# A change to a kernel

A Trainium2 kernel in Tile for eight cores. Each change is traced through the code before it is run; then its result is given, and at the end why.

## The inputs

From the reference program:

~~~python
D_MODEL = 1024
BATCH = 1
SEQ = 256
DEPTH = 2
HEAD_DIM = 64
ATTN_HEADS = 8
ATTN_WIDTH = ATTN_HEADS * HEAD_DIM
GLA_HEADS = 4
GLA_DK = 64
GLA_DV = 128
GLA_K_WIDTH = GLA_HEADS * GLA_DK
GLA_V_WIDTH = GLA_HEADS * GLA_DV
GLA_GATE_RANK = 16
GLA_TAU = 16.0
GLA_CHUNK = 64
MIX_WIDTH = ATTN_WIDTH + GLA_V_WIDTH
IN_WIDTH = 3 * ATTN_WIDTH + 2 * GLA_K_WIDTH + 2 * GLA_V_WIDTH + GLA_GATE_RANK
D_FF = -(-8 * D_MODEL // (3 * 256)) * 256
ROPE_THETA = 500000.0
ROPE_DIM = HEAD_DIM // 4
DILATED_PATTERNS = ((128, 1), (512, 4), (2048, 16))
N_PATTERNS = len(DILATED_PATTERNS)
N_KEYS = DILATED_PATTERNS[0][0] // DILATED_PATTERNS[0][1] + 1
Q_BLOCK = 128
RMS_EPS = 1e-6
kernel_name = "hymba_dilated_gla_hybrid"
F32 = jnp.float32
_drawn_inputs = setup_float32
def setup_float32(seed: int = 0) -> dict:
    key = jax.random.key(0)
    ks = jax.random.split(key, 16)
    L, D = DEPTH, D_MODEL
    def nrm(k, shape, fan_in):
        return jax.random.normal(k, shape, F32) * (fan_in ** -0.5)
    def gain(k, shape):
        return 1.0 + 0.05 * jax.random.normal(k, shape, F32)
    return {
        "x": jax.random.normal(ks[0], (BATCH, SEQ, D), F32),
        "mix_pre_norm": gain(ks[1], (L, D)),
        "mix_post_norm": gain(ks[2], (L, D)),
        "ffn_pre_norm": gain(ks[3], (L, D)),
        "ffn_post_norm": gain(ks[4], (L, D)),
        "w_in": nrm(ks[5], (L, D, IN_WIDTH), D),
        "gla_w_gate_up": nrm(ks[6], (L, GLA_GATE_RANK, GLA_K_WIDTH), GLA_GATE_RANK),
        "gla_b_gate": 0.1 * jax.random.normal(ks[7], (L, GLA_K_WIDTH), F32),
        "gla_out_norm": gain(ks[8], (L, GLA_V_WIDTH)),
        "attn_out_norm": gain(ks[9], (L, ATTN_WIDTH)),
        "w_out": nrm(ks[10], (L, MIX_WIDTH, D), MIX_WIDTH),
        "w_gate": nrm(ks[11], (L, D, D_FF), D),
        "w_up": nrm(ks[12], (L, D, D_FF), D),
        "w_down": nrm(ks[13], (L, D_FF, D), D_FF),
    }
def setup_float32(seed=0):
    import zlib
    import numpy as np
    out = dict(_drawn_inputs(seed))
    spreads = {}
    factors = {}
    for name, (base, spread) in spreads.items():
        noise = np.random.default_rng([zlib.crc32(name.encode()), seed]).standard_normal(out[name].shape)
        drawn = base * np.exp(spread * noise) if base else spread * noise
        out[name] = __import__('jax').numpy.asarray(drawn.astype(out[name].dtype))
    for name, factor in factors.items():
        out[name] = (out[name] * factor).astype(out[name].dtype)
    return out
def setup_inputs():
    return {k: jnp.asarray(v).astype(jnp.bfloat16) for k, v in setup_float32(0).items()}
~~~

## The kernel

This version passes the check below.

~~~python
import numpy as np
import ml_dtypes
import concourse.bass as bass
from concourse import mybir
A = mybir.ActivationFunctionType
O = mybir.AluOpType
BF = mybir.dt.bfloat16
F32 = mybir.dt.float32
CORES = ("core_a", "core_b", "hbm")
PAIRS = ("core_a", "core_b")
EPS = 1e-6
GROUPS = [list(range(8))]
def input_shard_spec():
    return {
        "x": (None, CORES, None),
        "gla_w_gate_up": (None, None, PAIRS),
        "gla_b_gate": (None, PAIRS),
        "gla_out_norm": (None, CORES),
        "attn_out_norm": (None, CORES),
        "w_gate": (None, None, CORES),
        "w_up": (None, None, CORES),
        "w_down": (None, CORES, None),
    }
def _decay_patterns():
    u = np.arange(128)[:, None]
    t = np.arange(128)[None, :]
    def level(half):
        mid = (t // (2 * half)) * 2 * half + half - 1
        return np.where(t > mid, (u > mid) & (u <= t), (u > t) & (u <= mid)) / 16.0
    ref = (t // 8) * 8 + 3
    base = (((u > ref) & (u <= t)).astype(float) - ((u > t) & (u <= ref))) / 16.0
    early, late = (u > t) / 16.0, (u <= t) / 16.0
    return np.concatenate(
        [early, level(8), base, -base, late, level(64), level(32), level(16), level(16)], axis=1
    )
def _block_masks():
    s = np.arange(128)[:, None]
    t = np.arange(128)[None, :]
    eight = (s // 16 == t // 16) & (s % 16 < 8) & (t % 16 >= 8)
    base = (s // 8 == t // 8) & (s <= t)
    return np.concatenate([eight, base], axis=1).astype(float)
def _rope():
    inv = 500000.0 ** (-(np.arange(8) * 2.0) / 16.0)
    ang = np.arange(256)[None, :] * inv[:, None]
    cos, sin = np.ones((64, 256)), np.zeros((64, 256))
    cos[0:8] = cos[8:16] = np.cos(ang)
    sin[0:8], sin[8:16] = np.sin(ang), -np.sin(ang)
    return np.concatenate([np.concatenate([cos / 8, cos]), np.concatenate([sin / 8, sin])], axis=1)
def _attn_mask():
    q = np.arange(256)[:, None]
    k = np.arange(256)[None, :]
    d = q - k
    mult = ((d >= 0) & (d <= 128)).astype(int) + ((d >= 0) & (d % 4 == 0)) + ((d >= 0) & (d % 16 == 0))
    m = np.where(mult > 0, np.log(np.maximum(mult, 1)), -30000.0)
    m = np.concatenate([m[0:128, 0:128], m[128:256, :]], axis=1)
    high = m.astype(ml_dtypes.bfloat16).astype(np.float64)
    return np.concatenate([high, m - high], axis=1)
def _square_consts():
    swap = np.zeros((128, 128))
    for base in (0, 64):
        for i in range(8):
            swap[base + i + 8, base + i] = 1
            swap[base + i, base + i + 8] = 1
    ones_d = np.full((128, 128), 1.0 / 1024)
    ones_h = np.zeros((128, 128))
    ones_h[0:64, 0:64] = 1.0 / 128
    ones_h[64:128, 64:128] = 1.0 / 512
    return np.concatenate([swap, ones_d, ones_h], axis=1)
def kernel(tc, ins, outs):
    nc = tc.nc
    E = mybir.EngineType
    with tc.sbuf_pool(name="const", bufs=1) as cp, tc.sbuf_pool(name="wts", bufs=1) as wp, \
            tc.sbuf_pool(name="work", bufs=2) as sp, tc.psum_pool(name="psum", bufs=7) as pp, \
            tc.psum_pool(name="pmain", bufs=1) as pm, \
            tc.manual_schedule(engines={E.PE, E.Activation, E.DVE}):
        _body(tc, ins, outs[0], cp, wp, sp, pp, pm)
def _body(tc, ins, out, cp, wp, sp, pp, pm):
    nc = tc.nc
    V, S, T, G = nc.vector, nc.scalar, nc.tensor, nc.gpsimd
    sync = mybir.DependencyInfo(mybir.DependencyClass.Sync, mybir.DependencyReason.DATA)
    LNEXP, SILU = "natural_log_exp_and_others", "silu_and_others"
    act = S.activation
    bf = lambda a: np.ascontiguousarray(a).astype(ml_dtypes.bfloat16)
    d_sq = nc.inline_tensor(bf(_square_consts()), name="c_sq")
    d_dec = nc.inline_tensor(bf(_decay_patterns()), name="c_dec")
    d_msk = nc.inline_tensor(bf(_block_masks()), name="c_msk")
    d_rope = nc.inline_tensor(bf(_rope()), name="c_rope")
    d_att = nc.inline_tensor(bf(_attn_mask()), name="c_att")
    def ps(cols=512, name="ps", dt=F32):
        return pp.tile([128, cols], dt, name=name, tag="ps")
    pid = nc.sync.partition_id()
    x_rows = cp.tile([32, 1024], BF, name="x_rows")
    S.dma_start(out=x_rows[:], in_=ins["x"][0, :, :])
    grow = [cp.tile([16, 128], BF, name="grow0"), cp.tile([50, 128], BF, name="grow1")]
    norm_rows = lambda n: ins[n].rearrange("l (k p) -> (l k) p", p=128)
    S.dma_start(out=grow[0][:], in_=norm_rows("mix_pre_norm"))
    sq_c = cp.tile([128, 384], BF, name="sq_c")
    S.dma_start(out=sq_c[:], in_=d_sq[:])
    swap, ones_d, ones_h = (sq_c[:, 128 * i:128 * i + 128] for i in range(3))
    ident = cp.tile([128, 128], BF, name="ident")
    G.memset(ident[:], 1.0)
    G.affine_select(ident[:], ident[:], [[1, 128]], O.is_equal, 0.0, base=0, channel_multiplier=-1)
    ident = ident[:]
    S.preload_act_table_set(LNEXP)
    dec = cp.tile([128, 1152], BF, name="dec")
    msk = cp.tile([128, 2, 128], BF, name="msk")
    rope = cp.tile([128, 2, 256], BF, name="rope")
    att = cp.tile([128, 2, 384], BF, name="att")
    w_in, w_g, w_u, w_d, w_o, w_gu = [], [], [], [], [], []
    def dma(after, **kw):
        i = nc.sync.dma_start(**kw)
        if after is not None:
            tc.add_manual_dep(i.ins, after.ins.name, sync, reason="paced load")
    def load_w_in(l, after):
        w = wp.tile([128, 8, 8, 64], BF, name=f"w_in{l}")
        src = ins["w_in"][l].rearrange("(k p) c -> p k c", p=128)
        gu = cp.tile([81, 64], BF, name=f"w_gu{l}")
        own = pid * 64
        pair = (pid // 2) * 64
        dma(after, out=w[:, :, 5, 0:16], in_=src[:, :, 3072:3088])
        dma(after, out=w[:, :, 4, :], in_=src[:, :, bass.ds(own + 2560, 64)])
        w_in.append(w[:].rearrange("p k a c -> p k (a c)"))
        w_gu.append(gu)
        cols = {0: own, 1: own + 512, 6: pair + 1536, 7: pair + 1792, 2: own + 1024, 3: own + 2048}
        def rest(after, which):
            for c in which:
                dma(after, out=w[:, :, c, :], in_=src[:, :, bass.ds(cols[c], 64)])
                if c == 0:
                    dma(after, out=gu[64:80, :], in_=ins["gla_w_gate_up"][l])
                    dma(after, out=gu[80:81, :], in_=ins["gla_b_gate"][l:l + 1, :])
        return rest
    def load_w_out(l, after, first):
        if first:
            w_o.append(wp.tile([128, 8, 1024], BF, name=f"w_out{l}"))
        r = 0 if first else 4
        for half, base in ((0, 512), (1, 0)):
            dma(after, out=w_o[l][64 * half:64 * half + 64, r:r + 4],
                in_=ins["w_out"][l, base + 64 * r:base + 64 * r + 256, :].rearrange("(r p) d -> p r d", p=64))
    def load_ffn_in(l, after, to, name):
        t = wp.tile([128, 8, 352], BF, name=f"{name}{l}")
        dma(after, out=t[:], in_=ins[name][l].rearrange("(k p) c -> p k c", p=128))
        to.append(t)
    def load_ffn_down(l, after):
        wd = wp.tile([128, 3, 1024], BF, name=f"w_d{l}")
        dma(after, out=wd[:, 0:2, :], in_=ins["w_down"][l, 0:256, :].rearrange("(f p) d -> p f d", p=128))
        dma(after, out=wd[0:96, 2, :], in_=ins["w_down"][l, 256:352, :])
        w_d.append(wd)
    rest_w_in = load_w_in(0, None)
    def load_constants(after):
        rest_w_in(after, (0, 1, 6, 7))
        dma(after, out=rope[:], in_=d_rope[:].rearrange("p (a t) -> p a t", a=2))
        dma(after, out=dec[:], in_=d_dec[:])
        rest_w_in(after, (2, 3))
        dma(after, out=att[:], in_=d_att[:].rearrange("p (a t) -> p a t", a=2))
        dma(after, out=msk[:], in_=d_msk[:].rearrange("p (a t) -> p a t", a=2))
        for i, n in enumerate(("mix_post_norm", "ffn_pre_norm", "ffn_post_norm")):
            dma(after, out=grow[1][16 * i:16 * i + 16, :], in_=norm_rows(n))
        dma(after, out=grow[1][48:50, 0:64], in_=ins["gla_out_norm"][:, :])
        dma(after, out=grow[1][48:50, 64:128], in_=ins["attn_out_norm"][:, :])
    eps = cp.tile([128, 1], F32, name="eps")
    V.memset(eps[:], EPS)
    gscale = cp.tile([128, 1], F32, name="gscale")
    V.memset(gscale[0:64], 0.125)
    V.memset(gscale[64:128], 1.0)
    glow = cp.tile([96, 256], BF, name="glow")
    V.memset(glow[64:96], 1.0)
    warm = cp.tile([128, 640], BF, name="warm")
    V.memset(warm[:], 0.0)
    psm = pm.tile([128, 3, 128], F32, name="psm")
    V.memset(psm[:], 0.0)
    pay = cp.tile([128, 8, 64], BF, name="pay")
    def keep_warm(n, rhs=None):
        junk = ps(512, "junk")
        for _ in range(n):
            r = warm[:, 128:640] if rhs is None else rhs
            T.matmul(junk[:, 0:r.free_size()], warm[:, 0:128], r, start=True, stop=True)
    one = cp.tile([1, 1], F32, name="one")
    V.memset(one[:], 1.0)
    rsx = cp.tile([128, 256], F32, name="rsx")
    G.memset(rsx[64:128], 1.0)
    gains = cp.tile([128, 66], F32, name="gains")
    gg = cp.tile([128, 24], F32, name="gg")
    h = cp.tile([128, 8, 32], F32, name="h")
    px = ps(256, "px", BF)
    for k in range(8):
        T.transpose(px[:, 32 * k:32 * k + 32], x_rows[:, 128 * k:128 * k + 128], ident[0:32, 0:32])
    pg = ps(128, "pg", BF)
    T.transpose(pg[:, 0:16], grow[0][:], ident[0:16, 0:16])
    V.tensor_copy(gains[:, 0:16], pg[:, 0:16])
    def transpose_gains():
        pg = ps(128, "pg", BF)
        T.transpose(pg[:, 0:50], grow[1][:], ident[0:50, 0:50])
        V.tensor_copy(gains[:, 16:66], pg[:, 0:50])
        V.tensor_tensor(gg[:, 0:16], gains[:, 16:32], gains[:, 32:48], O.mult)
        V.tensor_tensor(gg[:, 16:24], gains[:, 48:56], gains[:, 8:16], O.mult)
    def bc(g, lo=0, n=8):
        return g[:, lo:lo + n].unsqueeze(2).to_broadcast([128, n, 32])
    def gain(kind, l, lo=0, n=8):
        return bc(gains, kind * 16 + l * 8 + lo, n)
    def over(rs, n=8):
        return rs[:].unsqueeze(1).to_broadcast([128, n, 32])
    rs_made = []
    def rstd(squares):
        pn = ps(32, "pn")
        for i, (sq, n) in enumerate(squares):
            for k in range(n):
                T.matmul(pn[:], ones_d, sq[:, k, :], start=i == 0 and k == 0,
                         stop=i == len(squares) - 1 and k == n - 1)
        lg = sp.tile([128, 32], F32, name="lg")
        act(lg[:], pn[:], A.Ln, bias=eps[:])
        rs = sp.tile([128, 32], F32, name="rs")
        rs_made.append(act(rs[:], lg[:], A.Exp, scale=-0.5))
        return rs
    def exchange(parts, name, shape, **kw):
        got = [sp.tile(s, p.dtype, name=f"{name}{i}") for i, (p, s) in enumerate(zip(parts, shape))]
        with tc.collective(replica_groups=GROUPS, shared_outs=[g[:] for g in got], sems=len(parts)) as cc:
            incs = []
            for g, p, sem in zip(got, parts, cc.sems):
                incs.append(cc.remote_dma_broadcast_einops(g[:], p[:], remote_sem=sem, **kw))
            for g, sem, inc in zip(got, cc.sems, incs):
                cc.wait_inc(sem, inc, acquire=[g[:]])
        return got
    GATHER = dict(repeat="R p f -> S p R f")
    def gather(parts, squares, early, loads, rs=None):
        ag = [sp.tile([128, 8, 64], BF, name=f"ag{i}") for i in range(4)]
        rsf = sp.tile([128, 8, 32], F32, name="rsf")
        with tc.collective(replica_groups=GROUPS, shared_outs=[a[:] for a in ag] + [rsf[:]], sems=5) as cc:
            for i in range(4):
                inc = cc.remote_dma_broadcast_einops(ag[i][:], parts[i][:], remote_sem=cc.sems[i], **GATHER)
                cc.wait_inc(cc.sems[i], inc, acquire=[ag[i][:]])
            early(ag)
            rs = rstd(squares) if rs is None else rs
            loads(rs_made[-1])
            inc = cc.remote_dma_broadcast_einops(rsf[:], rs[:], remote_sem=cc.sems[4], **GATHER)
            cc.wait_inc(cc.sems[4], inc, acquire=[rsf[:]])
        return ag, rsf[:].rearrange("p r t -> p (r t)")
    def chunk(ag, k):
        return ag[k // 2][:, :, 32 * (k % 2):32 * (k % 2) + 32]
    def proj(out_, w, lo, n, ag, ks=range(8)):
        for k in ks:
            m = T.matmul(out_, w[:, k, lo:lo + n], chunk(ag, k), start=k == 0, stop=k == 7)
        return m
    parts = []
    for i in range(4):
        hn = sp.tile([128, 64], BF, name=f"hn{i}")
        m = V.tensor_tensor(hn[:].rearrange("p (k t) -> p k t", k=2),
                            px[:, 64 * i:64 * i + 64].rearrange("p (k t) -> p k t", k=2), gain(0, 0, 2 * i, 2), O.mult)
        parts.append(hn)
    load_constants(m)
    sq = sp.tile([128, 8, 32], BF, name="sq")
    act(sq[:].rearrange("p k t -> p (k t)"), px[:], A.Square)
    V.tensor_copy(h[:], px[:].rearrange("p (k t) -> p k t", k=8))
    rs0 = rstd([(sq, 8)])
    squares = None
    def post_norm(half, kind, l, both, hg, keep, each=2, dt=BF, update=True):
        pw, mg, own, squares = [], [], [], []
        for i in range(2):
            p = half(i)
            pw.append(p)
            sq = sp.tile([128, 4, 32], BF, name=f"sqh{i}")
            act(sq[:], p, A.Square)
            squares.append((sq, 4))
            g = sp.tile([128, 4, 32], dt, name=f"mg{i}")
            V.tensor_tensor(g[:], p, bc(both, 4 * i, 4), O.mult)
            mg.append(g)
        if update:
            for i in range(2):
                g = sp.tile([128, 4, 32], F32, name=f"m1{i}")
                V.tensor_tensor(g[:], pw[i], gain(kind, l, 4 * i, 4), O.mult)
                own.append(g)
        rs = rstd(squares)
        keep_warm(keep)
        parts = []
        for i in range(0, 8, each):
            a, b = i // 4, i % 4
            t = sp.tile([128, each, 32], mg[0].dtype, name=f"t{i}")
            V.tensor_tensor(t[:], mg[a][:, b:b + each], over(rs, each), O.mult)
            hn = sp.tile([128, 32 * each], BF, name=f"hn{i // each}")
            V.tensor_tensor(hn[:].rearrange("p (k t) -> p k t", k=each), t[:], hg[:, i:i + each], O.add)
            parts.append(hn)
        new = []
        def finish():
            for i in range(2):
                g = own[i]
                V.tensor_tensor(g[:], g[:], over(rs, 4), O.mult)
                V.tensor_tensor(h[:, 4 * i:4 * i + 4], h[:, 4 * i:4 * i + 4], g[:], O.add)
                sq = sp.tile([128, 4, 32], BF, name=f"sqn{i}")
                act(sq[:], h[:, 4 * i:4 * i + 4], A.Square)
                new.append((sq, 4))
        return parts, new, finish
    for l in range(2):
        w = w_in[l]
        psc, pd, pqk = ps(384, "psc"), ps(256, "pd"), ps(256, "pqk")
        def early(ag):
            keep_warm(5)
            for i in range(2 if l else 0):
                T.matmul(psc[:], ident, att[:, i, :], start=i == 0, stop=False, skip_group_check=True)
            proj(pd[0:80, :], w, 256, 80, ag, range(4))
        def loads(m):
            load_w_out(l, m, True)
            load_w_out(l, m, False)
            if l:
                load_ffn_in(l, m, w_g, "w_gate")
        ag, rsf = gather(parts, squares, early, loads, None if l else rs0)
        proj(pqk[:], w, 0, 128, ag, range(4))
        proj(pd[0:80, :], w, 256, 80, ag, range(4, 8))
        proj(pqk[:], w, 0, 128, ag, range(4, 8))
        G.tensor_copy(rsx[0:64], rsf[0:64])
        V.tensor_tensor(glow[64:80, :], pd[64:80, :], rsf[64:80], O.mult)
        t1 = sp.tile([128, 256], BF, name="t1")
        V.tensor_tensor(t1[:], pqk[:], rope[:, 0, :], O.mult)
        t2 = sp.tile([128, 256], BF, name="t2")
        V.tensor_tensor(t2[:], pqk[:], rope[:, 1, :], O.mult)
        pz = ps(128, "pz")
        for j in range(2):
            T.matmul(pz[:, 64 * j:64 * j + 64], glow[64:81, 128 * j:128 * j + 128], w_gu[l][64:81, :],
                     start=True, stop=True)
        ab = sp.tile([128, 128], F32, name="ab")
        act(ab[:], pz[:], A.Abs)
        act(ab[:], ab[:], A.Exp, scale=-1.0)
        act(ab[:], ab[:], A.Ln, bias=1.0)
        gr = sp.tile([64, 256], F32, name="gr")
        V.tensor_tensor(gr[:], pd[0:64, :], rsf[0:64], O.mult)
        gc = sp.tile([64, 256], F32, name="gc")
        zc = sp.tile([128, 128], F32, name="zc")
        V.tensor_scalar(zc[:], pz[:], -160.0, 0.0, O.max, O.min)
        prc = ps(2, "prc")
        for j in range(2):
            T.matmul(prc[:, j:j + 1], rsf[0:1, 128 * j:128 * j + 128], one[:], start=True, stop=True)
        vsc = sp.tile([128, 2, 2], F32, name="vsc")
        pgk = ps(256, "pgk")
        proj(pgk[:], w, 384, 128, ag)
        prq = ps(512, "prq")
        def rope_half(c):
            T.matmul(prq[0:64, 256 * c:256 * c + 256], ident[:, 64 * c:64 * c + 64], t1[:], start=True, stop=False)
            T.matmul(prq[0:64, 256 * c:256 * c + 256], swap[:, 64 * c:64 * c + 64], t2[:], start=False, stop=True)
        rope_half(0)
        la = sp.tile([128, 2, 64], BF, name="la")
        V.tensor_tensor(la[:].rearrange("p j k -> p (j k)"), zc[:], ab[:], O.subtract)
        V.tensor_scalar(gc[:], gr[:], -80.0, None, O.max)
        gqk = sp.tile([128, 2, 256], BF, name="gqk")
        act(gqk[:, 0], pgk[:], A.Copy, scale=gscale[:])
        with tc.high_priority():
            G.tensor_copy(gqk[0:64, 1], gqk[64:128, 0])
            G.tensor_copy(gqk[64:128, 1], gqk[0:64, 0])
        act(vsc[:, :, 0], prc[:], A.Copy)
        act(vsc[:, :, 1], prc[:], A.Square)
        ex = sp.tile([128, 2, 4, 128], BF, name="ex")
        pe = [ps(512, "pe0"), ps(512, "pe1")]
        for j in range(2):
            if j == 0:
                T.matmul(pe[j][0:64, :], la[:, j, :], dec[:, 0:512], start=True, stop=True)
            else:
                T.matmul(pe[j][0:64, 0:128], la[:, j, :], dec[:, 512:640], start=True, stop=True)
                T.matmul(pe[j][0:64, 128:512], la[:, j, :], dec[:, 128:512], start=True, stop=True)
            T.matmul(pe[j][64:128, :], la[:, j, :], dec[:, 640:1152], start=True, stop=True)
            act(ex[:, j].rearrange("p s t -> p (s t)"), pe[j][:], A.Exp)
            if j == 0:
                rope_half(1)
        if l == 0:
            for i in range(2):
                T.matmul(psc[:], ident, att[:, i, :], start=i == 0, stop=False, skip_group_check=True)
            transpose_gains()
        pv = ps(256, "pv")
        proj(pv[:], w, 128, 128, ag, range(4))
        x0 = sp.tile([128, 2, 3, 128], BF, name="x0")
        x1 = sp.tile([128, 2, 3, 128], BF, name="x1")
        def decayed(j):
            t = slice(128 * j, 128 * j + 128)
            V.tensor_tensor(x0[:, j], ex[:, j, 0:3], gqk[:, 0, t].unsqueeze(1).to_broadcast([128, 3, 128]), O.mult)
            V.tensor_tensor(x1[:, j, 0:2], ex[:, j, 0:2], gqk[:, 1, t].unsqueeze(1).to_broadcast([128, 2, 128]), O.mult)
            V.tensor_tensor(x1[:, j, 2], ex[:, j, 3], gqk[:, 1, t], O.mult)
        qk_t = sp.tile([64, 2, 256], BF, name="qk_t")
        V.tensor_tensor(qk_t[:], prq[0:64, :].rearrange("p (c t) -> p c t", c=2),
                        rsf[0:64].unsqueeze(1).to_broadcast([64, 2, 256]), O.mult)
        q_t, k_t = qk_t[:, 0], qk_t[:, 1]
        decayed(0)
        T.matmul(psc[:, 0:128], q_t[:, 0:128], k_t[:, 0:128], start=False, stop=False, skip_group_check=True)
        T.matmul(psc[:, 128:384], q_t[:, 128:256], k_t[:], start=False, stop=True, skip_group_check=True)
        proj(pv[:], w, 128, 128, ag, range(4, 8))
        sig = sp.tile([64, 256], F32, name="sig")
        act(sig[:], gc[:], A.Exp, scale=-1.0)
        act(sig[:], sig[:], A.Ln, bias=1.0)
        vt = sp.tile([128, 256], BF, name="vt")
        act(vt[:], pv[:], A.Copy)
        act(sig[:], sig[:], A.Exp, scale=-1.0)
        mx = sp.tile([128, 2], F32, name="mx")
        V.reduce_max(mx[:, 0:1], psc[:, 0:128], axis=mybir.AxisListType.X, negate=True)
        V.reduce_max(mx[:, 1:2], psc[:, 128:384], axis=mybir.AxisListType.X, negate=True)
        decayed(1)
        keep_warm(2)
        vv = sp.tile([128, 2, 128], BF, name="vv")
        pvt = ps(256, "pvt", BF)
        for j in range(2):
            T.transpose(pvt[:, 128 * j:128 * j + 128], vt[:, 128 * j:128 * j + 128], ident)
        p8 = ps(512, "p8")
        prob = sp.tile([128, 384], BF, name="prob")
        sm = sp.tile([128, 2], F32, name="sm")
        act(prob[:, 0:128], psc[:, 0:128], A.Exp, bias=mx[:, 0:1], accum_out=sm[:, 0:1])
        act(prob[:, 128:384], psc[:, 128:384], A.Exp, bias=mx[:, 1:2], accum_out=sm[:, 1:2])
        rc = sp.tile([128, 2], F32, name="rc")
        V.reciprocal(rc[:], sm[:])
        dg = sp.tile([128, 2, 128], BF, name="dg")
        for i in range(2):
            V.tensor_scalar(dg[:, i], ident, rc[:, i:i + 1], None, O.mult)
        V.tensor_tensor(vv[:].rearrange("p j (a c) -> p j a c", a=2), pvt[:].rearrange("p (j a c) -> p j a c", j=2, a=2),
                        vsc[:].unsqueeze(3).to_broadcast([128, 2, 2, 64]), O.mult)
        am = sp.tile([128, 3, 128], BF, name="am")
        for j in range(2):
            for slot, half in ((0, 64), (1, 32), (2, 16)):
                for a in range(0, 128, 2 * half):
                    T.matmul(psm[a:a + half, j, a + half:a + 2 * half], x0[64:128, j, slot, a:a + half],
                             x1[64:128, j, slot, a + half:a + 2 * half], start=True, stop=True)
            if j:
                T.matmul(psm[:, 2, :], x1[0:64, 0, 0], x0[0:64, 1, 0], start=True, stop=True)
            for s in (1, 2):
                T.matmul(p8[:, 256 * j + 128 * s - 128:256 * j + 128 * s], x1[0:64, j, s], x0[0:64, j, s],
                         start=True, stop=True)
        pt = ps(384, "pt")
        T.matmul(pt[:, 0:128], prob[:, 0:128], dg[:, 0], start=True, stop=True)
        T.matmul(pt[:, 128:256], prob[:, 128:256], dg[:, 1], start=True, stop=True)
        T.matmul(pt[:, 256:384], prob[:, 256:384], dg[:, 1], start=True, stop=True)
        p_t = sp.tile([128, 384], BF, name="p_t")
        act(am[:], psm[:], A.Copy)
        act(p_t[:], pt[:], A.Copy)
        keep_warm(2)
        a8 = sp.tile([128, 2, 2, 128], BF, name="a8")
        for j in range(2):
            V.tensor_tensor(a8[:, j], p8[:, 256 * j:256 * j + 256].rearrange("p (a t) -> p a t", a=2), msk[:], O.mult)
        G.tensor_scalar(gr[:], gr[:], gains[0:64, 64 + l:65 + l], None, O.mult)
        G.tensor_tensor(pay[0:64, :, 32:64], gr[:].rearrange("p (r t) -> p r t", r=8),
                        sig[:].rearrange("p (r t) -> p r t", r=8), O.mult)
        G.tensor_copy(pay[64:128, :, 32:64],
                      gains[64:128, 64 + l:65 + l].unsqueeze(1).to_broadcast([64, 8, 32]))
        for j in range(2):
            po = ps(128, f"po{j}")
            gv = vv[:, j, 64:128]
            T.matmul(po[0:64, :], gv, am[:, j], start=True, stop=False)
            if j == 1:
                T.matmul(po[0:64, :], vv[:, 0, 64:128], am[:, 2], start=False, stop=False)
            for a in range(2):
                T.matmul(po[0:64, :], gv, a8[:, j, a], start=False, stop=a == 1)
            T.matmul(po[64:128, :], vv[:, 0, 0:64], p_t[:, 128 * j:128 * j + 128], start=True, stop=j == 0)
            if j == 1:
                T.matmul(po[64:128, :], vv[:, 1, 0:64], p_t[:, 256:384], start=False, stop=True)
            m = V.tensor_tensor(pay[:, 4 * j:4 * j + 4, 0:32], po[:].rearrange("p (r t) -> p r t", r=4),
                            rsx[:, 128 * j:128 * j + 128].rearrange("p (r t) -> p r t", r=4), O.mult)
        keep_warm(4)
        if l == 0:
            load_ffn_in(l, m, w_g, "w_gate")
        load_ffn_in(l, m, w_u, "w_up")
        if l:
            load_ffn_down(l, m)
        got, = exchange([pay], "got", [[128, 8, 64]], rearrange="R p S f -> S p R f")
        o_sq = sp.tile([128, 8, 32], BF, name="o_sq")
        V.tensor_tensor(o_sq[:], got[:, :, 0:32], got[:, :, 0:32], O.mult)
        og = sp.tile([128, 4, 2, 32], BF, name="og")
        V.tensor_tensor(og[:].rearrange("p a b t -> p (a b) t"), got[:, :, 0:32], got[:, :, 32:64], O.mult)
        hg = sp.tile([128, 8, 32], BF, name="hg")
        V.tensor_tensor(hg[:], h[:], gain(2, l), O.mult)
        pn = ps(128, "pnh")
        for b in range(2):
            T.matmul(pn[0:64, :].rearrange("p (a t) -> p a t", a=4), ones_h[:, 0:64],
                     o_sq[:].rearrange("p (a b) t -> p a b t", b=2)[:, :, b, :], start=b == 0, stop=b == 1)
        for r in range(8):
            T.matmul(pn[64:128, :].rearrange("p (a t) -> p a t", a=4), ones_h[:, 64:128],
                     o_sq[:, r, :].unsqueeze(1).to_broadcast([128, 4, 32]), start=r == 0, stop=r == 7)
        rh = sp.tile([128, 4, 32], F32, name="rh")
        act(rh[:].rearrange("p a t -> p (a t)"), pn[:], A.Ln, bias=eps[:])
        act(rh[:], rh[:], A.Exp, scale=-0.5)
        mixed = sp.tile([128, 4, 2, 32], BF, name="mixed")
        V.tensor_tensor(mixed[:], og[:], rh[:].unsqueeze(2).to_broadcast([128, 4, 2, 32]), O.mult)
        keep_warm(3)
        def w_out_half(i):
            p = ps(128, f"pw{i}")
            for d in range(4):
                c = 128 * (4 * i + d)
                for r in range(8):
                    T.matmul(p[:, 32 * d:32 * d + 32], w_o[l][:, r, c:c + 128], mixed[:, r // 2, r % 2, :],
                             start=r == 0, stop=r == 7)
            return p[:].rearrange("p (k t) -> p k t", k=4)
        parts, squares, finish = post_norm(w_out_half, 1, l, gg[:, 8 * l:8 * l + 8], hg, keep=4)
        state = {}
        def early(ag):
            keep_warm(5, parts[1][:])
            state["g"], state["u"] = ps(256, "pgt"), ps(256, "pup")
            proj(state["g"][:], w_g[l], 0, 128, ag, range(4))
        finish()
        def loads(m):
            if l == 0:
                load_ffn_down(l, m)
                state["rest"] = load_w_in(1, m)
                state["rest"](m, (0, 1, 6, 7))
        ag, rsf = gather(parts, squares, early, loads)
        S.preload_act_table_set(SILU)
        hid = sp.tile([128, 3, 256], BF, name="hid")
        for f, n in ((0, 128), (1, 128), (2, 96)):
            if f == 0:
                pgt, pup = state["g"], state["u"]
                proj(pup[0:n, :], w_u[l], 0, n, ag, range(4))
                proj(pgt[0:n, :], w_g[l], 0, n, ag, range(4, 8))
                proj(pup[0:n, :], w_u[l], 0, n, ag, range(4, 8))
            else:
                pgt, pup = ps(256, "pgt"), ps(256, "pup")
                proj(pgt[0:n, :], w_g[l], 128 * f, n, ag)
                proj(pup[0:n, :], w_u[l], 128 * f, n, ag)
            gt = sp.tile([128, 256], F32, name="gt")
            V.tensor_tensor(gt[0:n], pgt[0:n, :], rsf[0:n], O.mult)
            si = sp.tile([128, 256], F32, name="si")
            act(si[0:n], gt[0:n], A.Silu)
            up = sp.tile([128, 256], F32, name="up")
            V.tensor_tensor(up[0:n], pup[0:n, :], rsf[0:n], O.mult)
            V.tensor_tensor(hid[0:n, f, :], up[0:n], si[0:n], O.mult)
        S.preload_act_table_set(LNEXP)
        hg = sp.tile([128, 8, 32], BF, name="hg")
        if l == 0:
            V.tensor_tensor(hg[:], h[:], gain(0, 1), O.mult)
        parts = [sp.tile([128, 8, 2, 32], BF, name=f"pay2{q}") for q in range(4)]
        pdn = [ps(256, f"pdn{d}") for d in range(4)]
        def down(d, fs):
            for f in fs:
                n = 96 if f == 2 else 128
                T.matmul(pdn[d][:], w_d[l][0:n, f, 128 * d:128 * d + 128], hid[0:n, f, :], start=f == 0, stop=f == 2)
        for d in range(4):
            down(d, (0, 1))
        for d in range(8):
            if d < 4:
                down(d, (2,))
            else:
                pdn.append(ps(256, f"pdn{d}"))
                down(d, (0, 1, 2))
            src = pdn[d][:].rearrange("p (r t) -> p r t", r=8)
            if d % 2:
                act(parts[d // 2][:, :, 1, :], src, A.Copy)
            else:
                V.tensor_copy(parts[d // 2][:, :, 0, :], src)
        parts = [p[:].rearrange("p r k t -> p r (k t)") for p in parts]
        part = exchange(parts, "part", [[128, 8, 64]] * 4, rearrange="R p S f -> S p R f")
        keep_warm(3)
        def sum_half(i):
            pf = ps(128, f"pf{i}")
            for q in range(2):
                for r in range(8):
                    m = T.matmul(pf[:, 64 * q:64 * q + 64], ident, part[2 * i + q][:, r, :], start=r == 0, stop=r == 7)
            if l == 0 and i == 0:
                state["rest"](m, (2, 3))
            return pf[:].rearrange("p (k t) -> p k t", k=4)
        if l == 0:
            parts, squares, finish = post_norm(sum_half, 3, l, gg[:, 16:24], hg, keep=4)
            finish()
        else:
            parts, _, _ = post_norm(sum_half, 3, l, gains[:, 56:64], h, keep=4, each=4, dt=F32, update=False)
    rows = cp.tile([128, 256], BF, name="rows")
    for i in range(2):
        po = ps(256, f"pout{i}", BF)
        for k in range(4):
            p = 64 * i + 32 * (k // 2)
            T.matmul(po[p:p + 32, 128 * (k % 2):128 * (k % 2) + 128], parts[i][:, 32 * k:32 * k + 32], ident,
                     is_transpose=True, start=True, stop=True)
        V.tensor_copy(rows[64 * i:64 * i + 64, :], po[64 * i:64 * i + 64, :])
    fin = cp.tile([128, 8, 256], BF, name="fin")
    halves = [slice(64 * i, 64 * i + 64) for i in range(2)]
    with tc.collective(replica_groups=GROUPS, shared_outs=[fin[p] for p in halves], sems=2) as cc:
        for p, sem in zip(halves, cc.sems):
            inc = cc.remote_dma_broadcast_einops(fin[p], rows[p], remote_sem=sem, **GATHER)
            cc.wait_inc(sem, inc, acquire=[fin[p]])
    dst = out[0].rearrange("(r p) (g d) -> g p r d", p=32, g=4)
    for g in range(4):
        (nc.sync, nc.scalar)[g % 2].dma_start(out=dst[g], in_=fin[32 * g:32 * g + 32])
~~~

## The check

Each version is built for the chip and then run in the instruction-level simulator with its race detector on. The run must end, and the outputs must be finite and agree with the reference within bounds. A version can fail by a data race, a semaphore race, a deadlock, NaN or inf, wrong values, a read of memory that it has not written, or a refusal by the build. The simulator fills memory that was never written with NaN and refuses most reads of bytes that still belong to an earlier tile. Tile gives a tile its slot at its first write; tiles of one tag take their slots in the order in which the code first writes them, while other ready work may be reordered; a deadlock over slots is found when the kernel is built.

## Change 1, to the kernel above

~~~diff
--- before.py
+++ after.py
@@ -88,9 +88,9 @@
     d_att = nc.inline_tensor(bf(_attn_mask()), name="c_att")
     def ps(cols=512, name="ps", dt=F32):
         return pp.tile([128, cols], dt, name=name, tag="ps")
+    x_rows = cp.tile([32, 1024], BF, name="x_rows")
+    nc.sync.dma_start(out=x_rows[:], in_=ins["x"][0, :, :])
     pid = nc.sync.partition_id()
-    x_rows = cp.tile([32, 1024], BF, name="x_rows")
-    S.dma_start(out=x_rows[:], in_=ins["x"][0, :, :])
     grow = [cp.tile([16, 128], BF, name="grow0"), cp.tile([50, 128], BF, name="grow1")]
     norm_rows = lambda n: ins[n].rearrange("l (k p) -> (l k) p", p=128)
     S.dma_start(out=grow[0][:], in_=norm_rows("mix_pre_norm"))
@@ -147,8 +147,9 @@
         w_d.append(wd)
     rest_w_in = load_w_in(0, None)
     def load_constants(after):
-        rest_w_in(after, (0, 1, 6, 7))
+        rest_w_in(after, (0, 1))
         dma(after, out=rope[:], in_=d_rope[:].rearrange("p (a t) -> p a t", a=2))
+        rest_w_in(after, (6, 7))
         dma(after, out=dec[:], in_=d_dec[:])
         rest_w_in(after, (2, 3))
         dma(after, out=att[:], in_=d_att[:].rearrange("p (a t) -> p a t", a=2))
@@ -186,7 +187,7 @@
         T.transpose(px[:, 32 * k:32 * k + 32], x_rows[:, 128 * k:128 * k + 128], ident[0:32, 0:32])
     pg = ps(128, "pg", BF)
     T.transpose(pg[:, 0:16], grow[0][:], ident[0:16, 0:16])
-    V.tensor_copy(gains[:, 0:16], pg[:, 0:16])
+    first_gains = V.tensor_copy(gains[:, 0:16], pg[:, 0:16])
     def transpose_gains():
         pg = ps(128, "pg", BF)
         T.transpose(pg[:, 0:50], grow[1][:], ident[0:50, 0:50])
@@ -243,10 +244,10 @@
     parts = []
     for i in range(4):
         hn = sp.tile([128, 64], BF, name=f"hn{i}")
-        m = V.tensor_tensor(hn[:].rearrange("p (k t) -> p k t", k=2),
-                            px[:, 64 * i:64 * i + 64].rearrange("p (k t) -> p k t", k=2), gain(0, 0, 2 * i, 2), O.mult)
+        V.tensor_tensor(hn[:].rearrange("p (k t) -> p k t", k=2),
+                        px[:, 64 * i:64 * i + 64].rearrange("p (k t) -> p k t", k=2), gain(0, 0, 2 * i, 2), O.mult)
         parts.append(hn)
-    load_constants(m)
+    load_constants(first_gains)
     sq = sp.tile([128, 8, 32], BF, name="sq")
     act(sq[:].rearrange("p k t -> p (k t)"), px[:], A.Square)
     V.tensor_copy(h[:], px[:].rearrange("p (k t) -> p k t", k=8))
@@ -292,25 +293,32 @@
         w = w_in[l]
         psc, pd, pqk = ps(384, "psc"), ps(256, "pd"), ps(256, "pqk")
         def early(ag):
-            keep_warm(5)
+            keep_warm(5 if l else 1)
             for i in range(2 if l else 0):
                 T.matmul(psc[:], ident, att[:, i, :], start=i == 0, stop=False, skip_group_check=True)
-            proj(pd[0:80, :], w, 256, 80, ag, range(4))
+            proj(pd[0:80, :], w, 256, 80, ag, range(4 if l else 8))
         def loads(m):
+            if l:
+                load_w_out(l, m, True)
+                load_w_out(l, m, False)
+                load_ffn_in(l, m, w_g, "w_gate")
+        ag, rsf = gather(parts, squares, early, loads, None if l else rs0)
+        if l:
+            proj(pqk[:], w, 0, 128, ag, range(4))
+            proj(pd[0:80, :], w, 256, 80, ag, range(4, 8))
+            proj(pqk[:], w, 0, 128, ag, range(4, 8))
+        G.tensor_copy(rsx[0:64], rsf[0:64])
+        m = V.tensor_tensor(glow[64:80, :], pd[64:80, :], rsf[64:80], O.mult)
+        if l == 0:
             load_w_out(l, m, True)
             load_w_out(l, m, False)
-            if l:
-                load_ffn_in(l, m, w_g, "w_gate")
-        ag, rsf = gather(parts, squares, early, loads, None if l else rs0)
-        proj(pqk[:], w, 0, 128, ag, range(4))
-        proj(pd[0:80, :], w, 256, 80, ag, range(4, 8))
-        proj(pqk[:], w, 0, 128, ag, range(4, 8))
-        G.tensor_copy(rsx[0:64], rsf[0:64])
-        V.tensor_tensor(glow[64:80, :], pd[64:80, :], rsf[64:80], O.mult)
         t1 = sp.tile([128, 256], BF, name="t1")
-        V.tensor_tensor(t1[:], pqk[:], rope[:, 0, :], O.mult)
         t2 = sp.tile([128, 256], BF, name="t2")
-        V.tensor_tensor(t2[:], pqk[:], rope[:, 1, :], O.mult)
+        def rotate():
+            V.tensor_tensor(t1[:], pqk[:], rope[:, 0, :], O.mult)
+            V.tensor_tensor(t2[:], pqk[:], rope[:, 1, :], O.mult)
+        if l:
+            rotate()
         pz = ps(128, "pz")
         for j in range(2):
             T.matmul(pz[:, 64 * j:64 * j + 64], glow[64:81, 128 * j:128 * j + 128], w_gu[l][64:81, :],
@@ -322,6 +330,9 @@
         gr = sp.tile([64, 256], F32, name="gr")
         V.tensor_tensor(gr[:], pd[0:64, :], rsf[0:64], O.mult)
         gc = sp.tile([64, 256], F32, name="gc")
+        V.tensor_scalar(gc[:], gr[:], -80.0, None, O.max)
+        sig = sp.tile([64, 256], F32, name="sig")
+        act(sig[:], gc[:], A.Exp, scale=-1.0)
         zc = sp.tile([128, 128], F32, name="zc")
         V.tensor_scalar(zc[:], pz[:], -160.0, 0.0, O.max, O.min)
         prc = ps(2, "prc")
@@ -329,6 +340,8 @@
             T.matmul(prc[:, j:j + 1], rsf[0:1, 128 * j:128 * j + 128], one[:], start=True, stop=True)
         vsc = sp.tile([128, 2, 2], F32, name="vsc")
         pgk = ps(256, "pgk")
+        if l == 0:
+            proj(pqk[:], w, 0, 128, ag)
         proj(pgk[:], w, 384, 128, ag)
         prq = ps(512, "prq")
         def rope_half(c):
@@ -337,12 +350,14 @@
         rope_half(0)
         la = sp.tile([128, 2, 64], BF, name="la")
         V.tensor_tensor(la[:].rearrange("p j k -> p (j k)"), zc[:], ab[:], O.subtract)
-        V.tensor_scalar(gc[:], gr[:], -80.0, None, O.max)
+        if l == 0:
+            rotate()
         gqk = sp.tile([128, 2, 256], BF, name="gqk")
         act(gqk[:, 0], pgk[:], A.Copy, scale=gscale[:])
         with tc.high_priority():
             G.tensor_copy(gqk[0:64, 1], gqk[64:128, 0])
             G.tensor_copy(gqk[64:128, 1], gqk[0:64, 0])
+        act(sig[:], sig[:], A.Ln, bias=1.0)
         act(vsc[:, :, 0], prc[:], A.Copy)
         act(vsc[:, :, 1], prc[:], A.Square)
         ex = sp.tile([128, 2, 4, 128], BF, name="ex")
@@ -357,10 +372,7 @@
             act(ex[:, j].rearrange("p s t -> p (s t)"), pe[j][:], A.Exp)
             if j == 0:
                 rope_half(1)
-        if l == 0:
-            for i in range(2):
-                T.matmul(psc[:], ident, att[:, i, :], start=i == 0, stop=False, skip_group_check=True)
-            transpose_gains()
+        act(sig[:], sig[:], A.Exp, scale=-1.0)
         pv = ps(256, "pv")
         proj(pv[:], w, 128, 128, ag, range(4))
         x0 = sp.tile([128, 2, 3, 128], BF, name="x0")
@@ -375,38 +387,21 @@
                         rsf[0:64].unsqueeze(1).to_broadcast([64, 2, 256]), O.mult)
         q_t, k_t = qk_t[:, 0], qk_t[:, 1]
         decayed(0)
+        if l == 0:
+            for i in range(2):
+                T.matmul(psc[:], ident, att[:, i, :], start=i == 0, stop=False, skip_group_check=True)
         T.matmul(psc[:, 0:128], q_t[:, 0:128], k_t[:, 0:128], start=False, stop=False, skip_group_check=True)
         T.matmul(psc[:, 128:384], q_t[:, 128:256], k_t[:], start=False, stop=True, skip_group_check=True)
-        proj(pv[:], w, 128, 128, ag, range(4, 8))
-        sig = sp.tile([64, 256], F32, name="sig")
-        act(sig[:], gc[:], A.Exp, scale=-1.0)
-        act(sig[:], sig[:], A.Ln, bias=1.0)
-        vt = sp.tile([128, 256], BF, name="vt")
-        act(vt[:], pv[:], A.Copy)
-        act(sig[:], sig[:], A.Exp, scale=-1.0)
         mx = sp.tile([128, 2], F32, name="mx")
-        V.reduce_max(mx[:, 0:1], psc[:, 0:128], axis=mybir.AxisListType.X, negate=True)
-        V.reduce_max(mx[:, 1:2], psc[:, 128:384], axis=mybir.AxisListType.X, negate=True)
-        decayed(1)
-        keep_warm(2)
-        vv = sp.tile([128, 2, 128], BF, name="vv")
-        pvt = ps(256, "pvt", BF)
-        for j in range(2):
-            T.transpose(pvt[:, 128 * j:128 * j + 128], vt[:, 128 * j:128 * j + 128], ident)
-        p8 = ps(512, "p8")
         prob = sp.tile([128, 384], BF, name="prob")
         sm = sp.tile([128, 2], F32, name="sm")
-        act(prob[:, 0:128], psc[:, 0:128], A.Exp, bias=mx[:, 0:1], accum_out=sm[:, 0:1])
-        act(prob[:, 128:384], psc[:, 128:384], A.Exp, bias=mx[:, 1:2], accum_out=sm[:, 1:2])
-        rc = sp.tile([128, 2], F32, name="rc")
-        V.reciprocal(rc[:], sm[:])
-        dg = sp.tile([128, 2, 128], BF, name="dg")
-        for i in range(2):
-            V.tensor_scalar(dg[:, i], ident, rc[:, i:i + 1], None, O.mult)
-        V.tensor_tensor(vv[:].rearrange("p j (a c) -> p j a c", a=2), pvt[:].rearrange("p (j a c) -> p j a c", j=2, a=2),
-                        vsc[:].unsqueeze(3).to_broadcast([128, 2, 2, 64]), O.mult)
+        for c, cols in ((0, slice(0, 128)), (1, slice(128, 384))):
+            V.reduce_max(mx[:, c:c + 1], psc[:, cols], axis=mybir.AxisListType.X, negate=True)
+            act(prob[:, cols], psc[:, cols], A.Exp, bias=mx[:, c:c + 1], accum_out=sm[:, c:c + 1])
+        decayed(1)
+        p8 = ps(512, "p8")
         am = sp.tile([128, 3, 128], BF, name="am")
-        for j in range(2):
+        def gla_scores(j):
             for slot, half in ((0, 64), (1, 32), (2, 16)):
                 for a in range(0, 128, 2 * half):
                     T.matmul(psm[a:a + half, j, a + half:a + 2 * half], x0[64:128, j, slot, a:a + half],
@@ -416,6 +411,22 @@
             for s in (1, 2):
                 T.matmul(p8[:, 256 * j + 128 * s - 128:256 * j + 128 * s], x1[0:64, j, s], x0[0:64, j, s],
                          start=True, stop=True)
+        gla_scores(0)
+        proj(pv[:], w, 128, 128, ag, range(4, 8))
+        vt = sp.tile([128, 256], BF, name="vt")
+        act(vt[:], pv[:], A.Copy)
+        gla_scores(1)
+        vv = sp.tile([128, 2, 128], BF, name="vv")
+        pvt = ps(256, "pvt", BF)
+        for j in range(2):
+            T.transpose(pvt[:, 128 * j:128 * j + 128], vt[:, 128 * j:128 * j + 128], ident)
+        if l == 0:
+            transpose_gains()
+        rc = sp.tile([128, 2], F32, name="rc")
+        V.reciprocal(rc[:], sm[:])
+        dg = sp.tile([128, 2, 128], BF, name="dg")
+        for i in range(2):
+            V.tensor_scalar(dg[:, i], ident, rc[:, i:i + 1], None, O.mult)
         pt = ps(384, "pt")
         T.matmul(pt[:, 0:128], prob[:, 0:128], dg[:, 0], start=True, stop=True)
         T.matmul(pt[:, 128:256], prob[:, 128:256], dg[:, 1], start=True, stop=True)
@@ -427,6 +438,9 @@
         a8 = sp.tile([128, 2, 2, 128], BF, name="a8")
         for j in range(2):
             V.tensor_tensor(a8[:, j], p8[:, 256 * j:256 * j + 256].rearrange("p (a t) -> p a t", a=2), msk[:], O.mult)
+            if j == 0:
+                V.tensor_tensor(vv[:].rearrange("p j (a c) -> p j a c", a=2), pvt[:].rearrange("p (j a c) -> p j a c", j=2, a=2),
+                                vsc[:].unsqueeze(3).to_broadcast([128, 2, 2, 64]), O.mult)
         G.tensor_scalar(gr[:], gr[:], gains[0:64, 64 + l:65 + l], None, O.mult)
         G.tensor_tensor(pay[0:64, :, 32:64], gr[:].rearrange("p (r t) -> p r t", r=8),
                         sig[:].rearrange("p (r t) -> p r t", r=8), O.mult)
@@ -468,16 +482,19 @@
         rh = sp.tile([128, 4, 32], F32, name="rh")
         act(rh[:].rearrange("p a t -> p (a t)"), pn[:], A.Ln, bias=eps[:])
         act(rh[:], rh[:], A.Exp, scale=-0.5)
-        mixed = sp.tile([128, 4, 2, 32], BF, name="mixed")
-        V.tensor_tensor(mixed[:], og[:], rh[:].unsqueeze(2).to_broadcast([128, 4, 2, 32]), O.mult)
+        mixed = [sp.tile([128, 2, 2, 32], BF, name=f"mixed{i}") for i in range(2)]
+        for i in range(2):
+            V.tensor_tensor(mixed[i][:], og[:, 2 * i:2 * i + 2],
+                            rh[:, 2 * i:2 * i + 2].unsqueeze(2).to_broadcast([128, 2, 2, 32]), O.mult)
         keep_warm(3)
         def w_out_half(i):
             p = ps(128, f"pw{i}")
-            for d in range(4):
-                c = 128 * (4 * i + d)
-                for r in range(8):
-                    T.matmul(p[:, 32 * d:32 * d + 32], w_o[l][:, r, c:c + 128], mixed[:, r // 2, r % 2, :],
-                             start=r == 0, stop=r == 7)
+            for rs_ in (range(4), range(4, 8)):
+                for d in range(4):
+                    c = 128 * (4 * i + d)
+                    for r in rs_:
+                        T.matmul(p[:, 32 * d:32 * d + 32], w_o[l][:, r, c:c + 128], mixed[r // 4][:, r % 4 // 2, r % 2, :],
+                                 start=r == 0, stop=r == 7, skip_group_check=True)
             return p[:].rearrange("p (k t) -> p k t", k=4)
         parts, squares, finish = post_norm(w_out_half, 1, l, gg[:, 8 * l:8 * l + 8], hg, keep=4)
         state = {}
~~~

### Trace

1. Hunks in order.
 - Prologue: the `x_rows` load moves from the ACT queue to the sync queue, ahead of `partition_id()`.
 - `load_constants`: `rope` is loaded between columns (0, 1) and (6, 7). Its pacing instruction becomes `first_gains`, no longer the last `hn` multiply.
 - Layer head: `keep_warm(1)` and all of `pd` inside `early` for l=0. `load_w_out` for l=0 is paced by the `glow` multiply. `pqk` and `rotate()` move later for l=0.
 - `gc` and the three `sig` activations move earlier.
 - The att-mask matmuls on `psc` (tag "ps") and `transpose_gains` move later for l=0.
 - `reduce_max` and Exp are interleaved. The score matmuls become `gla_scores(j)`, placed around the second half of `pv`. The `vv` multiply moves after `a8[:, 0]`.
 - `mixed` splits into two `[128, 2, 2, 32]` tiles. `w_out_half` runs r in two halves with d inside, with `skip_group_check=True`.

2. Prologue. Could pacing on `first_gains` make a cycle? `first_gains` needs `pg`, which needs `grow[0]` (ACT queue) and `ident` (Pool). PE transposes `px` first, which needs `x_rows`. That load is on sync, issued before any paced load, and waits for nothing. No cycle. `rope` is first read in `rotate()`, long after, and its dependency is tracked by Tile.

3. l=0 `pd`. `proj(pd[0:80, :], w, 256, 80, ag, range(8))` starts at k=0 and stops at k=7. The four `ag` waits precede `early(ag)` in `gather`. The chain is contiguous in one bank. The l=1 path keeps its k split, 0–3 then 4–7, with `pqk` in another tile and so another bank. Complete.

4. Loads for l=0. `loads` does nothing there. `load_w_out(l, m, True)` follows the `glow` multiply, with `m` bound on that line. `w_o[0]` is appended before `w_out_half` reads it, and `m` is rebound in the `po` loop before `load_ffn_in` uses it. Names are in order.

5. Slots of tag "ps" (7). First writes for l=0 run: px, pg, pn, junk, pd, pz, prc (seven), then pqk, pgk, prq, pe0, pe1, pv, psc, p8, pvt, pg, pt, junk, po0, po1.
 - pqk is the eighth. px's readers (`hn`, Square, the `h` copy) all stand earlier.
 - pe1 and pv need slots such as those of pd and pz. Their readers (`glow`, `gr`; Abs, `zc`) stand earlier on DVE and ACT.
 - psc is the fourteenth. prc is read by the two `vsc` activations, before ex[0] on ACT.
 - p8 comes after `rotate()`, which frees pqk, and pvt after `gqk`, which frees pgk. The gains pg comes after `qk_t`, which frees prq.
 For l=1, psc is written early. When pv is first written, at most psc, prq, pe0, pe1, pv, pgk and prc stand, seven. Then p8 takes the one that `gqk` frees. No slot waits on a later instruction of its own engine.

6. `sig` and `gc`. `gr` is written by DVE, `gc` is clipped from it, then Exp, Ln and Exp follow on ACT in that order. The Pool instruction that overwrites `gr` in place stands later, and Tile orders it after the `gc` read. `pay` reads `sig` after the last Exp.

7. Is `gains` read before `transpose_gains` writes columns 16–65? Its first readers for those columns are the Pool lines `gains[0:64, 64 + l:65 + l]` and the `pay` copy, after the new call. `gain(2, l)` and `gg` come later still. Closed by that order.

8. `psc` for l=0. The mask matmul with start covers all 384 columns, then `psc[:, 0:128]` and `psc[:, 128:384]` accumulate with start=False. No other start touches that tile in between. The interleaved ACT and DVE reads share the bank, and Tile serialises them.

9. `gla_scores`. `decayed(0)` and `decayed(1)` both precede it in code, so x0 and x1 are written. Each psm and p8 matmul is a single start/stop, with nothing accumulated, so clearing bits does no harm. `am` still follows both calls. `vv` is written before `po` reads it, and `pvt` is held until then.

10. `mixed` indices. r=0 → mixed[0][:, 0, 0]; r=3 → mixed[0][:, 1, 1]; r=5 → mixed[1][:, 0, 1]; r=7 → mixed[1][:, 1, 1]. These match the former `[:, r // 2, r % 2, :]`. `og[:, 2 * i:2 * i + 2]` matches too. Shapes are legal.

11. `w_out_half` flags. `p = ps(128, ...)` is 128 fp32 columns, 512 bytes, inside one 2 KiB bank. Each output is `p[:, 32 * d:32 * d + 32]` on all 128 partitions, so all four quadrants. Does a start in one d disturb another d? The Trainium skill's PSUM page says that a first matmul clears the written-bits, not the data, over the whole 2 KiB bank on the quadrants it writes, and that a later matmul without the flag overwrites where the bit is clear.
 By hand, in PE issue order, which that page gives as the order in which PSUM writes land:
 - First pass, d=0: r=0 start; r=1..3 add. Columns 0–31 hold the sum of r=0..3, bits set.
 - d=1, r=0, `start=r == 0`: the bits of the whole bank clear, columns 0–31 included. Columns 32–63 are then built.
 - d=2 clears those of d=0 and d=1. d=3 clears all before it. After the pass only columns 96–127 have bits set.
 - Second pass, d=0, r=4, start=False: bits clear, so it overwrites. The sum r=0..3 is lost; r=5..7 add. The result is r=4..7 only.
 - d=1 and d=2: the same.
 - d=3, r=4: bits set, adds. This one holds all eight.

12. Does anything reinstate the first half? No memset, no other start and no separate tile per d is present. The earlier loop ran all eight r of one d before the next start, so the clear hit only finished groups. `skip_group_check=True` removes the check on open groups, so that check does not stop it.

13. Size of the effect. Six of eight 128-row blocks of the mix projection lose heads r=0..3, in both layers. `post_norm` squares this same tile, so its rstd is wrong too, and the result goes into `h` and the next gather. Values stay finite: the data are real partial sums and Ln gets a positive argument plus eps. An error of about half the terms of a unit-normed branch is far beyond bf16 rounding.

14. Weighing. Load pacing, slots, `sig`, `gains` and psm show no fault. The `w_out_half` accumulation fails on every schedule, since PE order is fixed by the code. The forecast is that the version builds and ends, with finite but wrong outputs.

Verdict before the run: it gives wrong values (chance of passing: 4 in 100).

### Result

The version read memory that it had not written, or went out of bounds.

~~~text
concourse.bass_interp.WorkerFailure: Worker process crashed during simulation: 1 (exit code 1), 2 (exit code 1), 3 (exit code 1), 4 (exit code 1), 5 (exit code 1), 6 (exit code 1), 7 (exit code 1), 8 (exit code 1)
Worker 1 raised RuntimeError: Attempt to read data for sbuf tensor t1_242 (id: 40) accessed memory that's uninitialized
(The other workers' errors are in this exception's `raised`, and on stderr.)
~~~

## Trying a fix

Worker 1's message names `t1_242`, an SBUF tensor read while uninitialized; the other workers crashed likewise. Only `rope_half` reads `t1`. For l=0 the change moved both rope multiplies into `rotate()`, called after the `la` subtract, but left `rope_half(0)` above it. Dependencies follow code order, so the PE matmul reading `t1` has no earlier write to wait for; `t2` has the same slip. The repair must put `rope_half(0)` after the layer-0 `rotate()`. Moving that call, not `rotate()`, keeps the intended `la`-first DVE order and passes no PE instruction. Step 11's separate fault also needs mending: each d's start clears the written-bits of the open groups. One zero matmul over all 128 columns opens the bank, and every product then accumulates, keeping the split over `mixed`.

~~~diff
--- before.py
+++ after.py
@@ -348,9 +348,9 @@
             T.matmul(prq[0:64, 256 * c:256 * c + 256], ident[:, 64 * c:64 * c + 64], t1[:], start=True, stop=False)
             T.matmul(prq[0:64, 256 * c:256 * c + 256], swap[:, 64 * c:64 * c + 64], t2[:], start=False, stop=True)
-        rope_half(0)
         la = sp.tile([128, 2, 64], BF, name="la")
         V.tensor_tensor(la[:].rearrange("p j k -> p (j k)"), zc[:], ab[:], O.subtract)
         if l == 0:
             rotate()
+        rope_half(0)
         gqk = sp.tile([128, 2, 256], BF, name="gqk")
         act(gqk[:, 0], pgk[:], A.Copy, scale=gscale[:])
@@ -490,4 +490,5 @@
         def w_out_half(i):
             p = ps(128, f"pw{i}")
+            T.matmul(p[:], warm[:, 0:128], warm[:, 128:256], start=True, stop=False, skip_group_check=True)
             for rs_ in (range(4), range(4, 8)):
                 for d in range(4):
@@ -495,5 +496,5 @@
                     for r in rs_:
                         T.matmul(p[:, 32 * d:32 * d + 32], w_o[l][:, r, c:c + 128], mixed[r // 4][:, r % 4 // 2, r % 2, :],
-                                 start=r == 0, stop=r == 7, skip_group_check=True)
+                                 start=False, stop=r == 7, skip_group_check=True)
             return p[:].rearrange("p (k t) -> p k t", k=4)
         parts, squares, finish = post_norm(w_out_half, 1, l, gg[:, 8 * l:8 * l + 8], hg, keep=4)
~~~

Both rope inputs are now written before either layer's `rope_half(0)`. PE order and the first writes of tag "ps" stay the same, so seven slots should still suffice. The zero matmul sets the bits of columns 0–127, after which all eight r add for every d, as the attention mask already opens `psc`. No SBUF is added. The remaining risk is a later fault of the large reorder that the early crash hid, such as a slot cycle or race. Chance of passing: 86 in 100.

The patched version passed the check.

The run confirms that the read of unwritten `t1` is gone and that no slot cycle or race shows behind it; the patched version was not run on a chip. The `w_out_half` hunk was not tested alone, so that fault is not proven by a run. The patch cures both and keeps the change's order, for one more matmul per half. Starting only at d=0, r=0 would be another mend by the PSUM page's rule.

## Why change 1 failed

A read depends only on a write that stands earlier in the code. The rule comes from the order in which Tile records accesses, and the message agrees with it. In the passing kernel the two `V.tensor_tensor` lines for `t1` and `t2` preceded `rope_half(0)`; in the failing version layer 1 still has that order, through `if l: rotate()`.

The second fault, found by step 11, rests on the PSUM page's zero region. Before the change all eight r of one d ran before the next start, so a clear met only finished groups.

A chip would be harmed too: by the code, the query half of `prq` in layer 0 would be made from whatever bytes SBUF held (not run).

The trace in hindsight. Step 1 recorded that "`pqk` and `rotate()` move later for l=0", but no later step asked who reads `t1` and `t2`. Step 5 used `rotate()` only as the reader that frees `pqk`. Steps 6, 7 and 9 made the write-before-read check for `sig`, `gains`, `x0`, `x1` and `vv`, but none made it for `t1` and `t2`, and step 14 then forecast that the version "builds and ends". Step 7 also names the Pool lines as the first readers of `gains` columns 16–65, although the two `gg` multiplies inside `transpose_gains` read columns 16–55 before them; those multiplies stand after the write, so its conclusion holds.

Step 13's "Values stay finite" has no ground for this version, since the query half of `prq` would be made from an unwritten `t1` and not from real data; the simulator refuses that read first. Steps 10 and 11, and the count of lost blocks in step 13, stand on the code and the PSUM page. The crash in layer 0 came before `w_out_half`, so no run showed the lost sums. The patched version does not lose them: its zero matmul is the only start in each `p`, and it sets the bits of all 128 columns before the first product.

Step 12's claim that `skip_group_check=True` removes the check on open groups is inferred from the name only.

To carry over. When writes move later in the code, for instance by being wrapped in a function that one branch calls later, list every reader of their values, those hidden in other local functions included, and check on each branch that every such read is issued after the writes.
